# A change to a kernel

A Trainium2 kernel in raw Bass. Each change is traced through the code before it is run; then its result is given, and at the end why.

## The inputs

From the reference program:

~~~python
D_MODEL = 1024
BATCH = 1
SEQ = 256
DEPTH = 2
MLA_HEADS = 6
MLA_Q_RANK = 384
MLA_KV_RANK = 256
MLA_NOPE = 64
MLA_ROPE = 32
MLA_QK = MLA_NOPE + MLA_ROPE
MLA_V = 64
DIFF_HEADS = 4
DIFF_QK = 64
DIFF_V = 2 * DIFF_QK
GQA_HEADS = 6
GQA_KV_HEADS = 2
GQA_GROUP = GQA_HEADS // GQA_KV_HEADS
GQA_DIM = 64
GRID_W = 64
Q_BLOCK = 128
ROPE_THETA = 10000.0
EPS = 1e-6
FFN_HIDDEN = -(-(8 * D_MODEL) // (3 * 256)) * 256
IN_SIZES = [
    MLA_Q_RANK, MLA_KV_RANK, MLA_ROPE,
    DIFF_HEADS * 2 * DIFF_QK, DIFF_HEADS * 2 * DIFF_QK, DIFF_HEADS * DIFF_V,
    GQA_HEADS * GQA_DIM, GQA_KV_HEADS * GQA_DIM, GQA_KV_HEADS * GQA_DIM,
]
IN_WIDTH = sum(IN_SIZES)
IN_OFFSETS = [int(v) for v in np.cumsum(IN_SIZES)[:-1]]
MIX_WIDTH = MLA_HEADS * MLA_V + DIFF_HEADS * DIFF_V + GQA_HEADS * GQA_DIM
HEAD_DIM = 64
NA_HEADS = 8
NA_WIDTH = NA_HEADS * HEAD_DIM
NA_KH_MAX = 8
NA_KW = 16
NA_QCOLS = 16
NA_KCOLS = NA_QCOLS + NA_KW
SW_HEADS = 8
SW_KV_HEADS = 2
SW_WINDOW = 128
def setup_inputs(seed=0):
    out = dict(first_inputs(seed))
    for name, value in second_inputs(seed + 1).items():
        if name != "x":
            out[name + "_2"] = value
    return out
def setup_inputs(seed=0):
    import zlib
    import numpy as np
    out = dict(_drawn_inputs(seed))
    spreads = {}
    factors = {'mla_q_norm': 8.0,
     'mla_kv_norm': 8.0,
     'mla_q_gain': 8.0,
     'mla_k_gain': 8.0,
     'diff_q_gain': 4.109,
     'diff_k_gain': 3.832,
     'diff_out_gain': 4.325,
     'gqa_q_gain': 8.0,
     'gqa_k_gain': 8.0,
     'ffn_norm': 3.022,
     'emb_ln_g_2': 7.748,
     'emb_ln_b_2': 7.743,
     'b_gate_2': 34.288,
     'na_rpb_2': 8.0,
     'sw_sink_2': 64.0}
    for name, (base, spread) in spreads.items():
        noise = np.random.default_rng([zlib.crc32(name.encode()), seed]).standard_normal(out[name].shape)
        drawn = base * np.exp(spread * noise) if base else spread * noise
        out[name] = __import__('jax').numpy.asarray(drawn.astype(out[name].dtype))
    for name, factor in factors.items():
        out[name] = (out[name] * factor).astype(out[name].dtype)
    return out
~~~

## The kernel

This version passes the check below. Parts that the changes do not touch are left out, as marked.

~~~python
import math
from contextlib import ExitStack
import numpy as np
import concourse.bass as bass
from concourse import mybir
F32 = mybir.dt.float32
F32R = mybir.dt.float32r
I32 = mybir.dt.int32
U32 = mybir.dt.uint32
ALU = mybir.AluOpType
ACT = mybir.ActivationFunctionType
AX = mybir.AxisListType
P = 128
S = 256
TB = S // P
D = 1024
# ... lines 17 to 23 stand in the diff
MH, MQR, MKVR, MNOPE, MROPE, MV = 6, 384, 256, 64, 32, 64
MQK = MNOPE + MROPE
DH, DQ = 4, 64
DV = 2 * DQ
GH, GKV, GD = 6, 2, 64
C_CQ, C_CKV = 0, MQR
C_KR = C_CKV + MKVR
C_DQ = C_KR + MROPE
C_DK = C_DQ + 2 * DH * DQ
C_GQ = C_DK + 2 * DH * DQ
C_GK = C_GQ + GH * GD
C_GV = C_GK + GKV * GD
C_DV = C_GV + GKV * GD
W_IN1 = C_DV + DH * DV
MIX = MH * MV + DH * DV + GH * GD
O_ORDER = [3, 4, 5, 6, 0, 1, 2, 7, 8, 9]
FF1 = 2816
HD = 64
NH, SH, SKV = 8, 8, 2
W_NA = NH * HD
W_QKV2 = 3 * W_NA + SH * HD + 2 * SKV * HD
C_QS = 3 * W_NA
# ... lines 46 to 48 left out
GRID_W = 64
# ... lines 50 to 54 left out
HALF = GROUP // 2
# ... lines 56 to 60 left out
def chunks_in1():
    return [(C_CQ, MQR), (C_CKV, MKVR + MROPE), (C_DQ, 2 * DH * DQ), (C_DK, 2 * DH * DQ), (C_DV, DH * DV),
            (C_GQ, GH * GD), (C_GK, 2 * GKV * GD)]
# ... lines 64 to 76 left out
N_NA = W_NA // P
# ... lines 78 to 108 left out
A_END = A_T3 + TB * DV
N_QK1 = 2 * DH + GH // GKV + 1
N_QK = N_QK1 + 2 * MH - 2 * DH
# ... lines 112 to 114 left out
B_SS = B_G + TB * 2 * D
# ... lines 116 to 120 left out
B_BT = B_SS + 2 * TB * S
NBT = 5
N_RS = 84
# ... lines 124 to 150 left out
    def at(self, d=0):
# ... lines 152 to 160 left out
def wait(e, sem, value):
    if not isinstance(value, int) or value > 0:
        e.wait_ge(sem, value)
# ... lines 164 to 171 left out
def build(nc, A):
    ctx = ExitStack()
    with ctx:
# ... lines 175 to 181 left out
        X = sb("X", [P, TB, D])
# ... lines 183 to 190 left out
        qk_t = sb("qk_t", [P, N_QK, S], F32R)
        qk_l = sb("qk_l", [P, N_QK, S], F32R)
        PP = sb("PP", [P, 2, TB, S])
# ... lines 194 to 202 left out
        bank = [ctx.enter_context(nc.psum_tensor(f"bank{i}", [P, 512], F32)) for i in range(8)]
# ... lines 204 to 210 left out
        SS = arena[:, B_SS:B_BT].rearrange("p (b t n) -> p b t n", b=2, t=TB)
        BT = arena[:, B_BT:B_T].rearrange("p (b t n) -> p b t n", b=NBT, t=TB)
        OT_hi, OT_lo = qk_t[:, 0:2 * N_NA, :], qk_l[:, 0:2 * N_NA, :]
# ... lines 214 to 217 left out
        YE_hi = qk_t[:, 0:D // S, :].rearrange("p b n -> p (b n)")
        YE_lo = qk_t[:, D // S:2 * D // S, :].rearrange("p b n -> p (b n)")
        SET = qk_t[:, 2 * D // S:2 * D // S + 4, :]
        XT = [halves_at[:, i, :, :] for i in range(2)]
        SE2 = picks_at[:, :, :]
        x_sets = [(x_hi, x_lo), (qk_l[:, 0:KD, :], qk_l[:, KD:2 * KD, :])]
# ... lines 224 to 228 left out
        BG = PP[:, :, :, :].rearrange("p b t n -> p (b t n)")
        BG2 = PT[:, :, :, :].rearrange("p b t n -> p (b t n)")
        t1, t2 = BG, BG2
        sc_mla = arena[:, A_MLA:A_T3]
        t3 = arena[:, A_T3:A_END]
        hT_hi, hT_lo = x_hi[:, KD:KD + 2, :], x_lo[:, KD:KD + 2, :]
        at = [0]
        def sm(n):
            at[0] += n
            assert at[0] <= SMALL
            return small[:, at[0] - n:at[0]]
        half_c = sm(64)
        ms, rs = sm(N_RS), sm(N_RS)
        ssx, ssk = sm(2), sm(2)
# ... lines 243 to 248 stand in the diff
        dv, ev, w0, w1 = sm(2), sm(2), sm(2), sm(2)
        CW, POS = sm(2 * XW), sm(2 * XW)
        MSK = sm(16)
        oh0, oh1, tmp8 = sm(16), sm(16), sm(16)
        cntm = sm(8)
        cw_in, cw_slot, cw_pair = sm(4), sm(4), sm(4)
        og_col = sm(1)
        eps_c = sm(1)
        kr1, kr2 = sm(TB * MROPE), sm(TB * MROPE)
        iota8 = sm(8)
# ... lines 259 to 265 left out
        w_used = sem("w_used")
# ... lines 267 to 290 left out
        acc_dve = sem("acc_dve")
# ... lines 292 to 294 left out
        qk_lo = sem("qk_lo")
        s_full = sem("s_full")
        mx_done = sem("mx_done")
        p_ready = sem("p_ready")
        pt_full = sem("pt_full")
# ... lines 300 to 340 left out
        def split_hi(e, st, d):
# ... lines 342 to 344 left out
            wait(e, w_used, st.done(d) - SPLIT)
# ... lines 346 to 372 left out
            def link(self, ins):
                ins.then_inc(dve_step, 1)
                self.chain.n += 1
                self.e.wait_ge(dve_step, self.chain.at())
# ... lines 377 to 393 left out
        def mm3(pe, out, xh, xl, wh, wl, first, last):
            pe.matmul(out, xh, wh, start=first, stop=False)
            pe.matmul(out, xh, wl, start=False, stop=False)
            return pe.matmul(out, xl, wh, start=False, stop=last)
        def tp_stage(E, src, blocks, k0, gain=None, parts=1, banks=(4, 5, 6, 7), between=None):
            e = E.e
            E.pairs = (blocks + 1) // 2
            for b0 in range(0, blocks, 2):
                nb = min(2, blocks - b0)
                if E.kind == "pe":
                    e.wait_ge(tp_src, E.src.at(1 + b0 * parts // blocks))
                pb = bank[banks[E.tp.n % len(banks)]][:, 0:nb * S]
                if E.kind == "pe":
                    wait(e, tp_lo, E.tp.at(1 - len(banks)))
# ... lines 408 to 412 left out
                elif E.kind == "act":
# ... lines 414 to 416 left out
                    else:
                        for b in range(nb):
                            i = nc.scalar.activation(x_hi[:, k0 + b0 + b, :], pb[:, b * S:(b + 1) * S], ACT.Copy,
                                                     scale=gain[:, b0 + b:b0 + b + 1])
# ... lines 421 to 439 left out
        def rsqrt(E, at, n):
            if E.kind == "pool":
                E.e.wait_ge(ms_ready, E.rs.at(1))
                r = slice(at, at + n)
                E.e.tensor_tensor(rs[:, r], ms[:, r], half_c[:, 0:n], ALU.pow).then_inc(rs_ready, 1)
            E.rs.n += 1
        def need_rs(E, n=None):
            E.e.wait_ge(rs_ready, E.rs.at() if n is None else n)
# ... lines 448 to 452 left out
        def row_scale(E, eps):
            if E.kind == "pool":
                e = E.e
                e.wait_ge(sq_done, E.xr.at(1))
                e.tensor_scalar(msx, ssx, 1.0 / D, eps, ALU.mult, ALU.add).then_inc(msx_done, 1)
# ... lines 458 to 462 left out
        def norm_transposes(E, gain, banks, first=False):
# ... lines 464 to 466 left out
        def gemm_cols(E, width, evac_act, evac_dve, fresh=False, aside=None, kn=KD, b=None):
# ... lines 468 to 473 left out
            if E.kind == "pe":
                wait(e, acc_act, E.acc.at(1 - 2))
                wait(e, acc_dve, E.acc.at(1 - 2))
# ... lines 477 to 495 left out
            if E.kind == "dve":
                e.wait_ge(w_used, E.st.done(-1))
                evac_dve(bank[b + 1]).then_inc(acc_dve, 1)
            E.acc.n += 1
        def gemm_rows(E, nh, k0, b0=0):
# ... lines 501 to 512 left out
        def scalar_rows(E, fn, b0=0):
# ... lines 514 to 551 left out
        def unit(E, bk, dst, srcs, w=P, scale=1.0, gains=None, lag=1):
# ... lines 553 to 557 left out
            if E.kind == "pe":
                wait(e, qk_lo, E.qk.at(1 - lag))
# ... lines 560 to 563 left out
            if E.kind == "act":
                e.wait_ge(qk_full, E.qk.at(1))
                if gains is None:
                    i = nc.scalar.mul(hi, p3, scale)
                else:
                    for b in range(nb):
                        i = nc.scalar.activation(hi[:, b, :], p3[:, b, :], ACT.Copy, scale=gains[:, b:b + 1])
                i.then_inc(qk_hi, 1)
            if E.kind == "dve":
                e.wait_ge(qk_hi, E.qk.at(1))
                if gains is None:
                    i = e.scalar_tensor_tensor(lo, p3, scale, hi.bitcast(F32), ALU.mult, ALU.subtract)
# ... lines 576 to 579 left out
                i.then_inc(qk_lo, 1)
# ... lines 581 to 583 left out
        def attention(E, maps, aside, act_copies=False, units=None, lag=1):
            e = E.e
            M = len(maps)
# ... lines 587 to 592 left out
            def copy(m):
                g = E.map.at(m)
                e.wait_ge(pt_full, g + 1)
                wait(e, o_full, g + 1 - 2)
                src = bank[2][:, :].rearrange("p (k n) -> p k n", k=TB)
                if E.kind == "act":
                    nc.scalar.copy(PT[:, m % 2, :, :], src).then_inc(pt_act, 1)
                else:
                    e.tensor_copy(PT[:, m % 2, :, :], src).then_inc(pt_dve, 1)
            values = E.acc.at()
            for step in range(M + lag + 1):
                m = step - lag
                if 0 <= m < M and E.kind == "act" and by_act(m):
                    copy(m)
# ... lines 607 to 656 stand in the diff
                if 0 <= m < M:
                    g = E.map.at(m)
                    tbk = bank[2]
                    if E.kind == "pe":
                        e.wait_ge(p_ready, g + 1)
                        if m:
                            e.wait_ge(*copied(m - 1))
                        wait(e, qk_lo, E.b2)
                        for kb in range(TB):
                            for tb in range(TB):
                                i = e.transpose(tbk[:, kb * S + tb * P:kb * S + (tb + 1) * P],
                                                PP[:, m % 2, tb, kb * P:(kb + 1) * P], ident[:, :])
                        i.then_inc(pt_full, 1)
# ... lines 670 to 672 left out
                if 0 <= m < M:
                    a = maps[m]
                    g = E.map.at(m)
                    w = a["width"]
                    ob = O_BANK
                    sc2 = slice(2 * (m % 4), 2 * (m % 4) + 2)
                    if E.kind == "pe":
                        if m == 0:
                            wait(e, acc_act, values)
                            wait(e, acc_dve, values)
                        e.wait_ge(*copied(m))
                        wait(e, o_done, g)
                        for tb in range(TB):
                            for kb in range(TB):
                                i = e.matmul(ob[:, tb * w:(tb + 1) * w], PT[:, m % 2, kb, tb * P:(tb + 1) * P],
# ... lines 688 to 695 stand in the diff
                        e.wait_ge(o_full, g + 1)
# ... lines 697 to 705 stand in the diff
                if units and not units(step, True):
                    units(step)
                aside(step)
                if units and units(step, True):
                    if E.kind == "pe" and step < M + lag:
                        e.wait_ge(*copied(step - lag))
                    units(step)
            E.pa.n += sum(by_act(m) for m in range(M))
            E.pd.n += sum(not by_act(m) for m in range(M))
            E.map.n += M
        def paired_attention(E, maps, aside, pairs_before):
            e = E.e
            M = len(maps)
            def copied(m):
                return (pt_act, E.pa.at(m // 2 + 1)) if m % 2 == 0 else (pt_dve, E.pd.at(m // 2 + 1))
            def copy(m):
                e.wait_ge(pt_full, E.map.at(m) + 1)
                wait(e, ot_full, pairs_before + m // 2)
                src = bank[2][:, :].rearrange("p (k n) -> p k n", k=TB)
                if E.kind == "act":
                    nc.scalar.copy(PT[:, m % 2, :, :], src).then_inc(pt_act, 1)
                else:
                    e.tensor_copy(PT[:, m % 2, :, :], src).then_inc(pt_dve, 1)
            def scores(two, m):
                for i, a in enumerate(two):
                    e.wait_ge(a.get("made", qk_lo), a["ready"]())
                wait(e, mx_done, E.map.at(m))
                for tb in range(TB):
                    t = slice(tb * P, (tb + 1) * P)
                    for step in range(3):
                        for i, a in enumerate(two):
                            (qb, q0, q1), (kb, k0, k1) = a["q"], a["k"]
                            q = (qk_l if step == 2 else qk_t)[q0:q1, qb, t]
                            k = (qk_l if step == 1 else qk_t)[k0:k1, kb, :]
                            x = e.matmul(bank[i][:, tb * S:(tb + 1) * S], q, k, start=step == 0, stop=step == 2)
                            if tb == TB - 1 and step == 2:
                                x.then_inc(s_full, 1)
            for step in range(M + 2):
# ... lines 744 to 746 left out
                if m < M:
                    a = maps[m]
                    g = E.map.at(m)
                    sc2 = slice(2 * (m % 4), 2 * (m % 4) + 2)
                    if E.kind == "pe" and m % 2 == 0:
                        scores(maps[m:m + 2], m)
                    if E.kind == "dve":
                        e.wait_ge(s_full, g + 1)
                        a["bias_wait"](E)
                        wait(e, p_ready, g + 1 - 2)
# ... lines 757 to 761 left out
                        i.then_inc(mx_done, 1)
                    if E.kind == "act":
                        e.wait_ge(mx_done, g + 1)
                        wait(e, pt_full, g + 1 - 2)
                        if "sink" in a:
                            nc.scalar.activation(esink[:, sc2], negm[:, sc2], ACT.Exp, bias=a["sink"], scale=1.0)
                        for tb in range(TB):
                            j = 2 * (m % 4) + tb
                            i = nc.scalar.activation(PP[:, m % 2, tb, :], SS[:, m % 2, tb, :], ACT.Exp,
                                                     bias=negm[:, j:j + 1], scale=-1.0,
                                                     accum_out=psum_[:, j:j + 1])
                        i.then_inc(p_ready, 1)
                    if E.kind == "dve":
                        if m % 2 == 0 and m:
                            copy(m - 1)
                        e.wait_ge(p_ready, g + 1)
# ... lines 778 to 786 left out
                if 0 <= m < M:
                    if E.kind == "pe":
# ... lines 789 to 795 left out
                        i.then_inc(pt_full, 1)
                    if E.kind == "dve" and m == M - 1:
                        copy(m)
                if step >= 3 and step % 2 == 1:
# ... lines 800 to 802 left out
                    if E.kind == "pe":
                        e.wait_ge(*copied(2 * p))
                        e.wait_ge(*copied(2 * p + 1))
                        wait(e, ot_lo, n - 2)
# ... lines 807 to 835 left out
        def first_layer(E, l):
# ... lines 837 to 840 left out
            at_q, at_k, at_g = 0, TB * nd, 2 * TB * nd
            at_l = at_g + TB * ng
            at_m = at_l + 4
            at_d = at_m + 2 * TB * MH
            assert at_d + TB * DH <= N_RS
            rows_made = {}
            nq, nk = MQR // P, MKVR // P
            gg = GH // GKV
            b_gq, b_cq = 2 * nd // 2, 2 * nd // 2 + gg + 1
# ... lines 850 to 859 left out
            def rotate(part, c, f, at):
# ... lines 861 to 872 left out
                if part == 1 and c == C_DQ:
                    rows_made["diff"] = E.rs.at()
                    if E.kind == "dve":
                        E.link(crossed(E, x, 8, f, [(0, DQ)], z, 0))
                        E.link(e.tensor_tensor(x, x, over_heads(CT[:, :, f:f + DQ], 8), ALU.mult))
                        e.tensor_tensor(x, x, z, ALU.add).then_inc(qk_src, 1)
# ... lines 879 to 887 left out
            def latent_squares(part):
# ... lines 889 to 902 left out
                if part == 1:
                    if E.kind == "dve":
                        e.wait_ge(hs_done, E.hs.at())
                        e.tensor_scalar(ms[:, at_l:at_l + 4], ms[:, at_l:at_l + 4], 1.0, EPS, ALU.mult,
                                        ALU.add).then_inc(ms_ready, 1)
                    rsqrt(E, at_l, 4)
                    rows_made["latent"] = E.rs.at()
            def latent_blocks(which):
                if E.kind == "pe" and which == 0:
                    e.wait_ge(tp_lo, E.tp.at())
                    e.wait_ge(acc_act, E.acc.at())
                    e.wait_ge(acc_dve, E.acc.at())
# ... lines 915 to 926 left out
            def gain_column():
                if E.kind == "pe":
                    e.wait_ge(tab_in, (l + 1) * 48)
                    e.wait_ge(qk_lo, E.qk.at())
# ... lines 931 to 945 left out
            def latent_rows(kn, n, b0, tiles, dst, j, aside):
                if E.kind == "act":
                    need_rs(E, rows_made["latent"])
                if E.kind == "pe":
                    e.wait_ge(qk_lo, E.qk.at())
                    if b0 == 4:
                        wait(e, acc_act, E.acc.at(-1))
                        wait(e, acc_dve, E.acc.at(-1))
# ... lines 954 to 974 left out
                if E.kind == "dve":
                    i.then_inc(acc_dve, 1)
# ... lines 977 to 995 left out
            def beside_dv(hx):
                if hx == 1 and E.kind == "pe":
                    e.wait_ge(acc_act, E.acc.at())
                    e.wait_ge(acc_dve, E.acc.at())
                if hx:
                    diff_blocks(hx // 3 * 2, hx % 2)
            def tables(part):
# ... lines 1003 to 1014 left out
                if E.kind == "act" and part == 2:
                    e.wait_ge(lam_sum, l + 1)
                    nc.scalar.activation(lame[:, :], lamv[:, :], ACT.Exp).then_inc(lam_exp, 1)
# ... lines 1018 to 1039 left out
            def place(n):
                return b_cq + n if b_cq + n < N_QK else b_cq + n - N_QK
            def latent_heads(step):
# ... lines 1043 to 1081 left out
                if step == 4 and E.kind == "dve":
                    need_rs(E, rows_made["mla"])
                    e.tensor_tensor(k4[:, :, :, 0:MNOPE], heads_view(yk, MH, MNOPE), scales(at_mk, MH, MNOPE), ALU.mult)
                    kb = kr1.rearrange("p (t h d) -> p t h d", t=TB, h=1)
# ... lines 1086 to 1093 left out
            def grouped(part, c, h, f, at):
# ... lines 1095 to 1107 left out
                if part == 1 and c == C_GQ:
                    rows_made["gqa"] = E.rs.at()
                    if E.kind == "dve":
                        E.link(crossed(E, x, h, f, turns, z, 0))
                        E.link(e.tensor_tensor(x, x, over_heads(CT[:, :, f:f + GD], h), ALU.mult))
                        e.tensor_tensor(x, x, z, ALU.add).then_inc(qk_src, 1)
# ... lines 1114 to 1168 left out
            def out_half(n):
# ... lines 1170 to 1178 left out
                if E.kind == "pe":
                    e.wait_ge(qk_lo, E.qk.at())
                    if n == 0:
                        e.wait_ge(acc_act, E.acc.at())
                        e.wait_ge(acc_dve, E.acc.at())
                E.half_step(use)
            def out_unit(bk, k, n, map_end, scale=1.0, lag=1):
                if E.kind == "pe":
                    e.wait_ge(o_done, E.map.at(map_end))
                unit(E, bk, (x_hi[:, k:k + n, :], x_lo[:, k:k + n, :]), [blk(O, (k + i) * P) for i in range(n)],
                     scale=scale, lag=lag)
            ready, made = {}, {}
            def units(step, ask=False):
                if ask:
                    return step in (15, 17, 19, 21)
                if 6 <= step < 6 + MH:
                    h = step - 6
                    if E.kind == "pe":
                        e.wait_ge(qk_src, made["mla"])
                        if step == 8:
                            e.wait_ge(acc_act, E.acc.at())
                            e.wait_ge(acc_dve, E.acc.at())
                    bk = 6 + step % 2 if step < 8 else 4 + step % 2
                    unit(E, bk, pair_of(place(2 * h), 2, MQK), [blk(QA, h * MQK, MQK), blk(KA, h * MQK, MQK)], w=MQK,
                         lag=2)
                    ready[h] = E.qk.at()
                if step == 11:
                    if E.kind in ("act", "dve"):
                        e.wait_ge(og_done, l + 1)
                    if E.kind == "pe":
                        e.wait_ge(qk_src, made["diff01"])
                        e.wait_ge(acc_act, E.acc.at())
                        e.wait_ge(acc_dve, E.acc.at())
                    out_unit(6, 3, 2, 2 * DH, scale=og_col[:, 0:1], lag=2)
                if step == 12 or step == 13:
                    j = 2 * (step - 12)
                    if E.kind == "pe":
                        e.wait_ge(qk_src, made["gq" if j == 0 else "gk"])
                    unit(E, 4 + step % 2, pair_of(b_gq + j), [blk(H, C_GQ + (j + i) * P) for i in range(2)], lag=2)
                    ready[MH] = E.qk.at()
                if step == 13:
                    if E.kind == "pe":
                        e.wait_ge(qk_src, made["diff23"])
                    out_unit(7, 5, 2, 2 * DH, scale=og_col[:, 0:1], lag=2)
                if step == 15:
                    out_unit(2, 0, 2, 2 * DH + 4)
# ... lines 1225 to 1233 stand in the diff
                    if step == 0 and E.kind == "pe":
                        wait(e, acc_act, E.acc.at())
                        wait(e, acc_dve, E.acc.at())
                    next(gq, None)
                if step in (8, 9, 10):
                    if step == 8 and E.kind == "pe":
                        e.wait_ge(qk_lo, ready[1])
                    next(gkv, None)
                if step >= 14:
                    out_half(step - 14)
                if step < 5:
                    latent_heads(step)
                    made["mla"] = E.qks.at()
                if step in (6, 7, 8):
                    if step == 8:
                        grouped(0, C_GQ, GH, F_GQ, at_g)
                    else:
                        diff_norm(0, step - 6)
                if step == 9:
                    grouped(1, C_GQ, GH, F_GQ, at_g)
                    made["gq"] = E.qks.at()
                    diff_norm(0, 2)
                    made["diff01"] = E.qks.at()
                if step in (10, 11):
                    diff_norm(DH // 2, step - 10)
                if step == 11:
                    grouped(0, C_GK, GKV, F_GK, at_g + TB * GH)
                if step == 12:
                    diff_norm(DH // 2, 2)
                    made["diff23"] = E.qks.at()
                    grouped(1, C_GK, GKV, F_GK, at_g + TB * GH)
# ... lines 1265 to 1288 stand in the diff
                                 out=O[:, :, MH * MV + DH * DV + h * GD:MH * MV + DH * DV + (h + 1) * GD]))
            attention(E, maps, fill, act_copies=True, units=units, lag=2)
            out_unit(2, 9, 1, 0)
            out_half(9)
            if E.kind == "dve":
                e.wait_ge(w_used, E.st.done(-1))
            add_to_x(E, 1.0, bank[4:8])
            norm_transposes(E, colg[:, l, CG_FFN:CG_FFN + KD], (0, 1))
            if l + 1 < LAYERS:
                pool_tables(E, l + 1)
# ... lines 1299 to 1307 left out
        def ffn(E, nc_, tbs, t0=0, hook=None, scaled=False, chain=0, enter=None):
# ... lines 1309 to 1319 left out
            def gu_half(hx, fresh=False, t0=t0, b0=0, free=False, xs=(x_hi, x_lo)):
                def use(wh, wl):
                    for j in range(2):
                        k = 2 * hx + j
                        w = slice(j * 512, (j + 1) * 512)
                        for tb in range(tbs):
                            t = slice(t0 + tb * P, t0 + (tb + 1) * P)
                            i = mm3(e, bank[b0 + tb][:, :], xs[0][:, k, t], xs[1][:, k, t], wh[:, w], wl[:, w],
                                    k == 0, k == KD - 1)
                    return i
                if E.kind == "pe" and hx == 0 and not free:
                    wait(e, h_ready, E.ff.at())
# ... lines 1332 to 1365 left out
            def act_mul(b0=0):
                n = E.ff.at(1)
                if E.kind == "act":
                    e.wait_ge(w_used, E.st.done(-1))
                    for tb in range(tbs):
                        i = nc.scalar.activation(SIL[:, tb, :], bank[b0 + tb][:, 0:FC], ACT.Silu,
                                                 scale=rsx[:, tb:tb + 1] if scaled else 1.0)
# ... lines 1373 to 1532 left out
        def ln_add(E, tb, alpha, banks, landed=None):
# ... lines 1534 to 1546 left out
        def ln_scale(E, tb):
# ... lines 1548 to 1550 left out
            if E.kind == "act":
# ... lines 1552 to 1555 left out
                nc.scalar.activation(msx[:, one], ssx[:, one], ACT.Identity, bias=eps_c,
                                     scale=1.0 / D).then_inc(ln_ms, 1)
# ... lines 1558 to 1567 left out
        def ln_last(E, tb):
            e = E.e
            if E.kind == "dve":
                e.wait_ge(ln_rs, TB * E.ln.at() + tb + 1)
                for c in range(2):
                    w = slice(c * 512, (c + 1) * 512)
                    e.scalar_tensor_tensor(X[:, tb, w], XS[:, tb, w], rsx[:, tb:tb + 1],
                                           GB[:, D + c * 512:D + (c + 1) * 512], ALU.mult, ALU.add).then_inc(
                                               tp_src, 1)
        def tb_blocks(E, tb, banks):
            e = E.e
            t = slice(tb * P, (tb + 1) * P)
            for u in range(2):
# ... lines 1581 to 1583 left out
                if E.kind == "pe":
                    e.wait_ge(tp_src, E.src.at(2 * tb + u + 1))
# ... lines 1586 to 1596 left out
        def crossing(E, alpha, tail, part, routed=False):
# ... lines 1598 to 1611 left out
            if E.kind == "pool":
                e.wait_ge(tp_src, E.src.at(2))
# ... lines 1614 to 1661 left out
        def second_mixer(E, l, enter):
# ... lines 1663 to 1685 left out
            def projected(b0, blk, scale):
                for _ in rows_halves(b0):
                    pass
                if E.kind in ("act", "dve"):
                    if E.kind == "act":
                        e.wait_ge(w_used, E.st.done(-1))
                    for j in range(2):
                        hi, lo = pair_of(blk + 2 * j, 2)
                        src = bank[b0 + j][:, :].rearrange("p (b n) -> p b n", n=S)
                        if E.kind == "act":
                            nc.scalar.mul(hi, src, scale).then_inc(proj_hi, 1)
# ... lines 1697 to 1700 left out
            def token_halves(b0, c, n):
# ... lines 1702 to 1719 left out
                kv = SKV if c == C_QS else 1
# ... lines 1721 to 1726 left out
                if E.kind == "dve":
                    e.tensor_copy(in_order(H2[:, 1, at:at + n]), as_laid(bank[b0 + 1][:, 0:n])).then_inc(acc_dve, 1)
# ... lines 1729 to 1737 left out
            def values_out():
# ... lines 1739 to 1743 left out
                if E.kind == "dve":
                    e.tensor_copy(H2[:, 1, 0:W_NA], bank[5][:, :]).then_inc(acc_dve, 1)
            def gates_out(b0, c):
                if E.kind == "act":
# ... lines 1748 to 1750 left out
                    for j in range(512 // P):
                        b = c * (512 // P) + j
                        nc.scalar.activation(GT[:, b, :], region(b0, j), ACT.Identity,
                                             bias=bcol[:, b:b + 1]).then_inc(gate_raw, 1)
# ... lines 1755 to 1767 left out
            def rotary():
                if E.kind == "dve":
# ... lines 1770 to 1786 left out
                    k0 = W_NA + SH * HD
# ... lines 1788 to 1831 left out
            def gated(j):
# ... lines 1833 to 1835 left out
                if E.kind == "dve":
# ... lines 1837 to 1842 left out
                    e.tensor_tensor(z, z, g, ALU.add).then_inc(yg_src, 1)
# ... lines 1844 to 1880 left out
            def next_half():
# ... lines 1882 to 1886 left out
                if E.kind == "pe":
                    e.wait_ge(bc_done, l + 1)
                    wait(e, acc_act, E.acc.at())
                    wait(e, acc_dve, E.acc.at())
# ... lines 1891 to 1895 left out
                for c in range(4):
                    if E.kind == "pe":
                        e.wait_ge(qk_lo, E.qk.at())
                        wait(e, gate_raw, n_gate + 4 * c - 4)
# ... lines 1900 to 1922 left out
            maps = []
            for h in range(NH):
                p0 = h % 2 * 64
                def bias_wait(E, h=h):
                    E.e.wait_ge(bt_in[h % (NBT - 1)], 16 * (l * (NH // (NBT - 1)) + h // (NBT - 1) + 1))
                j = h // 2
                maps.append(dict(q=(j, p0, p0 + 64), k=(N_NA + j, p0, p0 + 64),
                                 bias=BT[:, h % (NBT - 1)], bias_wait=bias_wait,
                                 v=lambda kb, h=h: H2[:, kb, h * HD:(h + 1) * HD],
                                 made=proj_lo, ready=lambda: n_proj + N_NA))
            for h in range(SH):
                kv, c = h // sg, h % 2 * HD
                maps.append(dict(q=(NH + h // 2, c, c + HD), k=(NH + SH // 2 + kv, c, c + HD),
                                 bias=BT[:, NBT - 1], bias_wait=lambda E: None,
                                 sink=sinkb[:, h:h + 1], nsink=nsinkb[:, h:h + 1],
                                 v=lambda kb, kv=kv: H2[:, kb, W_H2 - P + kv * HD:W_H2 - P + (kv + 1) * HD],
                                 ready=lambda: turned_at[0]))
# ... lines 1940 to 1983 left out
        def moe(E, enter):
# ... lines 1985 to 1991 left out
            if E.kind == "dve":
# ... lines 1993 to 2019 left out
                e.tensor_tensor(MSK, oh0, oh1, ALU.add).then_inc(route, 1)
            if E.kind == "act":
                e.wait_ge(top_done, 1)
                nc.scalar.activation(ev, dv, ACT.Exp).then_inc(exp_done, 1)
# ... lines 2024 to 2060 left out
        def split_tokens(E, tb):
            if E.kind == "act":
                nc.scalar.copy(XT[0][:, tb, :], X[:, tb, :]).then_inc(xt_hi, 1)
# ... lines 2064 to 2114 left out
        def gather_piece(E, p, buf, out=bank[2][:, 2 * P:4 * P], si=None):
# ... lines 2116 to 2144 left out
        def scatter(E, buf, first=False, last=False):
# ... lines 2146 to 2222 left out
                for c in range(2):
                    w = slice(c * 512, (c + 1) * 512)
                    e.wait_ge(ye_hi if c else ye_left_hi, n)
                    e.scalar_tensor_tensor(YE_lo[:, w], bank[4 + c][:, :], cw_slot[:, buf:buf + 1],
                                           YE_hi[:, w].bitcast(F32), ALU.mult, ALU.subtract).then_inc(
                                               ye_ready if c else ye_left, 1)
        def program(E):
            e = E.e
            if E.kind == "act":
                e.wait_ge(first_in, 32)
            if E.kind == "dve":
# ... lines 2234 to 2239 stand in the diff
                e.engine_nop().then_inc(tp_src, 2)
            if E.kind == "pe":
                e.wait_ge(first_in, 32)
            if E.kind == "pool":
                e.wait_ge(half_set, 1)
                e.wait_ge(hi_done, 2)
            pool_tables(E, 0)
            for l in range(LAYERS):
                tail = first_layer(E, l)
            alpha = 1.0
            def entering(tail, alpha):
# ... lines 2251 to 2260 left out
        def pool_tables(E, l):
            if E.kind == "pool":
# ... lines 2263 to 2265 left out
                e.dma_start(rowv, A["rowv"][l:l + 1, :].to_broadcast([P, ROWV])).then_inc(tab_in, 16)
        def pool_ln(E, n):
            if E.kind == "pool":
                e = E.e
                if n:
                    e.wait_ge(tp_src, E.src.at())
# ... lines 2272 to 2274 left out
                e.dma_start(GB, A["lngb"][n:n + 1, :].to_broadcast([P, 2 * D])).then_inc(lnb_in, 16)
        def pool_mixer(E, l):
# ... lines 2277 to 2283 left out
            e.dma_start(sinkb, A["sink"][l:l + 1, :].to_broadcast([P, SH])).then_inc(bg_in, 16)
# ... lines 2285 to 2288 left out
        def pool_bias(E, l, step):
            h = step + NBT - 2
            if E.kind == "pool" and NBT - 1 <= h < NH:
                E.e.wait_ge(mx_done, E.map.at(step))
# ... lines 2293 to 2299 left out
        def _(sp):
            sp.dma_start(X[:, :, :], A["x"].rearrange("(t p) n -> p t n", p=P)).then_inc(x_in, 16)
# ... lines 2302 to 2304 left out
            def load(slot, group, part):
                src = stream[group, :, part * HALF:(part + 1) * HALF]
                if not isinstance(group, int):
                    src = src.rearrange("o p n -> (o p) n")
                sp.dma_start(raw[:, slot, :], src).then_inc(raw_in[slot], 16)
            for h in range(RAW):
                load(h, h // 2, h % 2)
                if h == RAW // 2:
                    for dst, name in consts:
                        src = A[name]
                        if name in ("rotc", "rots"):
                            src = src.rearrange("(t p) n -> p t n", p=P)
                        sp.dma_start(dst, src).then_inc(c_in, 16)
# ... lines 2318 to 2336 left out
            for tb in range(TB):
                for c in range(2):
                    w = slice(c * 512, (c + 1) * 512)
                    sp.wait_ge(tp_src, SOURCES - 3 + 2 * tb + c)
                    sp.dma_start(A["out"].rearrange("(t p) n -> p t n", p=P)[:, tb, w], X[:, tb, w]).then_inc(out_done, 16)
# ... lines 2342 to 2393 left out
def _layout(a):
# ... lines 2395 to 2431 left out
    one, zero = np.ones((S, MNOPE), np.float32), np.zeros((S, MNOPE), np.float32)
# ... lines 2433 to 2447 left out
    first = np.clip(col - kw // 2, 0, GRID_W - kw)[:, None]
# ... lines 2449 to 2460 left out
def kernel(**inputs):
# ... lines 2462 to 2465 left out
    A = {n: nc.dram_tensor("in_" + n, v.shape, mybir.dt.from_np(v.dtype), kind="ExternalInput").ap()
         for n, v in arrays.items()}
    A["out"] = nc.dram_tensor("out_y", (S, D), F32, kind="ExternalOutput").ap()
# ... lines 2469 to 2471 left out
~~~

## The check

Each version is built for the chip and then run in the instruction-level simulator with its race detector on. The run must end, and the outputs must be finite and agree with the reference within bounds. A version can fail by a data race, a semaphore race, a deadlock, NaN or inf, wrong values, a read of memory that it has not written, or a refusal by the build. The simulator fills memory that was never written with NaN and refuses most reads of bytes that still belong to an earlier tile.

## Change 1, to the kernel above

~~~diff
--- before.py
+++ after.py
@@ -17,7 +17,7 @@
 KD = D // P
 LAYERS = 2
 EPS = 1e-6
-SMALL = 768
+SMALL = 864
 XW = 12
 LN_EPS = 1e-5
 ALPHA = (2 * LAYERS) ** 0.25
@@ -243,6 +243,7 @@
         mx, negm, psum_, rsum, esink = sm(8), sm(8), sm(8), sm(8), sm(8)
         lamv, lame, nlam = sm(2), sm(2), sm(1)
         sinkb, nsinkb = sm(8), sm(8)
+        zero, nrs = sm(1), sm(N_RS)
         sx, negmu, msx, rsx = sm(4), sm(2), sm(2), sm(2)
         rotc, rots = sm(TB * ROT), sm(TB * ROT)
         lg, m8, ixf = sm(16), sm(16), sm(16)
@@ -607,50 +608,43 @@
                 m = step
                 if m < M:
                     a = maps[m]
-                    sbk = bank[m % 2]
                     g = E.map.at(m)
                     sc2 = slice(2 * (m % 4), 2 * (m % 4) + 2)
-                    if E.kind == "pe":
-                        wait(e, p_ready, g + 1 - 2)
-                        e.wait_ge(a.get("made", qk_lo), a["ready"]())
-                        (qb, q0, q1), (kb, k0, k1) = a["q"], a["k"]
+                    pair = a.get("pair")
+                    if E.kind == "pe" and pair != 1:
+                        two = maps[m:m + 2] if pair == 0 else [a]
+                        for x in two:
+                            e.wait_ge(qk_lo, x["ready"]())
+                        wait(e, mx_done, g if pair == 0 else g - 1)
                         for tb in range(TB):
                             t = slice(tb * P, (tb + 1) * P)
-                            i = mm3(e, sbk[:, tb * S:(tb + 1) * S], qk_t[q0:q1, qb, t],
-                                    qk_l[q0:q1, qb, t], qk_t[k0:k1, kb, :], qk_l[k0:k1, kb, :],
-                                    True, True)
-                        i.then_inc(s_full, 1)
+                            for part in range(3):
+                                for n, x in enumerate(two):
+                                    (qb, q0, q1), (kb, k0, k1) = x["q"], x["k"]
+                                    q = (qk_l if part == 2 else qk_t)[q0:q1, qb, t]
+                                    k = (qk_l if part == 1 else qk_t)[k0:k1, kb, :]
+                                    i = e.matmul(bank[(m + n) % 2][:, tb * S:(tb + 1) * S], q, k,
+                                                 start=part == 0, stop=part == 2)
+                                    if tb == TB - 1 and part == 2:
+                                        i.then_inc(s_full, 1)
                     if E.kind == "dve":
+                        if "norms" in a:
+                            need_rs(E, a["rows_made"]())
+                            E.link(e.tensor_scalar(nrs[:, a["norms"]], rs[:, a["norms"]], -1.0, None, ALU.mult))
                         e.wait_ge(s_full, g + 1)
-                        if "bias" in a:
-                            a["bias_wait"](E)
-                            wait(e, p_ready, g + 1 - 2)
-                            for tb in range(TB):
-                                i = e.tensor_tensor_reduce(SS[:, m % 2, tb, :], sbk[:, tb * S:(tb + 1) * S],
-                                                           a["bias"][:, tb, :], 1.0, -3.0e38, ALU.add, ALU.max,
-                                                           mx[:, 2 * (m % 4) + tb:2 * (m % 4) + tb + 1])
-                            E.link(i)
-                            if "sink" in a:
-                                E.link(e.tensor_scalar(mx[:, sc2], mx[:, sc2], a["sink"], None, ALU.max))
-                        else:
-                            E.link(e.tensor_reduce(mx[:, sc2], sbk[:, :].rearrange("p (t n) -> p t n", t=TB),
-                                                   AX.X, ALU.max))
-                        if "rows" in a:
-                            need_rs(E, a["rows_made"]())
-                            e.scalar_tensor_tensor(negm[:, sc2], mx[:, sc2], -1.0, a["rows"], ALU.mult,
-                                                   ALU.mult).then_inc(mx_done, 1)
-                        else:
-                            e.tensor_scalar(negm[:, sc2], mx[:, sc2], -a["scale"], None, ALU.mult).then_inc(mx_done, 1)
+                        wait(e, pt_full, g + 1 - 2)
+                        for tb in range(TB):
+                            j = 2 * (m % 4) + tb
+                            i = e.tensor_tensor_reduce(PP[:, m % 2, tb, :], bank[m % 2][:, tb * S:(tb + 1) * S],
+                                                       zero.to_broadcast([P, S]), a["rows"][:, tb:tb + 1], 3.0e38,
+                                                       ALU.add, ALU.min, negm[:, j:j + 1])
+                        i.then_inc(mx_done, 1)
                     if E.kind == "act":
                         e.wait_ge(mx_done, g + 1)
-                        wait(e, pt_full, g + 1 - 2)
-                        if "sink" in a:
-                            nc.scalar.activation(esink[:, sc2], negm[:, sc2], ACT.Exp, bias=a["sink"], scale=1.0)
                         for tb in range(TB):
-                            src = SS[:, m % 2, tb, :] if "bias" in a else sbk[:, tb * S:(tb + 1) * S]
                             j = 2 * (m % 4) + tb
-                            i = nc.scalar.activation(PP[:, m % 2, tb, :], src, ACT.Exp, bias=negm[:, j:j + 1],
-                                                     scale=a["rows"][:, tb:tb + 1] if "rows" in a else a["scale"],
+                            i = nc.scalar.activation(PP[:, m % 2, tb, :], PP[:, m % 2, tb, :], ACT.Exp,
+                                                     bias=negm[:, j:j + 1], scale=-1.0,
                                                      accum_out=psum_[:, j:j + 1])
                         i.then_inc(p_ready, 1)
                 m = step - lag
@@ -688,8 +682,7 @@
                                              a["v"](kb), start=kb == 0, stop=kb == TB - 1)
                         i.then_inc(o_full, 1)
                     if E.kind == "dve":
-                        if "sink" in a:
-                            E.link(e.tensor_tensor(psum_[:, sc2], psum_[:, sc2], esink[:, sc2], ALU.add))
+                        e.wait_ge(p_ready, g + 1)
                         E.link(e.reciprocal(rsum[:, sc2], psum_[:, sc2]))
                         if a.get("minus"):
                             E.link(e.tensor_scalar(rsum[:, sc2], rsum[:, sc2], nlam[:, 0:1], None, ALU.mult))
@@ -697,9 +690,10 @@
                         src = ob[:, 0:TB * w].rearrange("p (t n) -> p t n", t=TB)
                         r = rsum[:, sc2].unsqueeze(2).to_broadcast([P, TB, w])
                         if a.get("minus"):
-                            tt = t3[:, 0:TB * w].rearrange("p (t n) -> p t n", t=TB)
-                            E.link(e.tensor_tensor(tt, src, r, ALU.mult))
-                            i = e.tensor_tensor(a["out"], a["out"], tt, ALU.add)
+                            for tb in range(TB):
+                                j = 2 * (m % 4) + tb
+                                i = e.scalar_tensor_tensor(a["out"][:, tb], src[:, tb], rsum[:, j:j + 1],
+                                                           a["out"][:, tb], ALU.mult, ALU.add)
                         else:
                             i = e.tensor_tensor(a["out"], src, r, ALU.mult)
                         i.then_inc(o_done, 1)
@@ -1225,9 +1219,9 @@
                 if step == 17:
                     out_unit(2, 2, 1, 2 * DH + 6)
                 if step == 19:
-                    out_unit(2, 7, 1, 2 * DH + 8)
+                    out_unit(2, 7, 1, 2 * DH + 9)
                 if step == 21:
-                    out_unit(2, 8, 1, 2 * DH + 10)
+                    out_unit(2, 8, 1, 2 * DH + 11)
             gq, gkv = column_halves(5, 4), column_halves(6, 6)
             def fill(step):
                 if step in (0, 2, 4, 6, 7):
@@ -1265,24 +1259,28 @@
                     grouped(2, C_GK, GKV, F_GK, at_g + TB * GH)
                     made["gk"] = E.qks.at()
             def rows(at, n):
-                return rs[:, at:at + n + 1:n]
+                return nrs[:, at:at + n + 1:n]
+            def first(h, at, n):
+                return dict(norms=slice(at, at + n)) if h == 0 else {}
             maps = []
             for h in range(DH):
                 for c in range(2):
                     o = MH * MV + h * DV
-                    maps.append(dict(q=(h, c * 64, c * 64 + 64), k=(DH + h, c * 64, c * 64 + 64),
+                    maps.append(dict(pair=c, **first(2 * h + c, at_q, 2 * TB * DH),
+                                     q=(h, c * 64, c * 64 + 64), k=(DH + h, c * 64, c * 64 + 64),
                                      rows=rows(at_q + 2 * h + c, 2 * DH), rows_made=lambda: rows_made["diff"],
                                      width=DV, minus=c == 1, ready=lambda h=h: diff_ready[h // 2],
                                      v=lambda kb, h=h: H[:, kb, C_DV + h * DV:C_DV + (h + 1) * DV],
                                      out=O[:, :, o:o + DV]))
             for h in range(MH):
-                maps.append(dict(q=(place(2 * h), 0, MQK), k=(place(2 * h + 1), 0, MQK), rows=rows(at_m + h, MH), rows_made=lambda: rows_made["mla"], width=MV,
+                maps.append(dict(**first(h, at_m, TB * MH), q=(place(2 * h), 0, MQK), k=(place(2 * h + 1), 0, MQK), rows=rows(at_m + h, MH), rows_made=lambda: rows_made["mla"], width=MV,
                                  ready=lambda h=h: ready[h],
                                  v=lambda kb, h=h: KV[:, kb, h * P + MNOPE:(h + 1) * P],
                                  out=O[:, :, h * MV:(h + 1) * MV]))
-            for h in range(GH):
-                kv = h // gg
-                maps.append(dict(q=(b_gq + h % gg, kv * 64, kv * 64 + 64), k=(b_gq + gg, kv * 64, kv * 64 + 64),
+            for i in range(GH):
+                kv = i % GKV
+                h = kv * gg + i // GKV
+                maps.append(dict(pair=kv, **first(i, at_g, TB * GH), q=(b_gq + h % gg, kv * 64, kv * 64 + 64), k=(b_gq + gg, kv * 64, kv * 64 + 64),
                                  rows=rows(at_g + 2 * (h % gg) + kv, GH), rows_made=lambda: rows_made["gqa"],
                                  width=GD, ready=lambda: ready[MH],
                                  v=lambda kb, kv=kv: H[:, kb, C_GV + kv * GD:C_GV + (kv + 1) * GD],
@@ -2234,6 +2232,7 @@
                 e.memset(half_c, -0.5).then_inc(half_set, 1)
                 e.wait_ge(half_set, 1)
                 e.memset(eps_c, LN_EPS)
+                e.memset(zero, 0.0)
                 E.link(e.memset(ms, 1.0))
                 e.wait_ge(first_in, 32)
                 e.wait_ge(x_in, 16)
~~~

### Trace

1. The hunks in order.
 - `SMALL` goes from 768 to 864.
 - `zero` (1 column) and `nrs` (84) are taken from `small`.
 - The score block of `attention` changes. PE writes banks 0 and 1, in pairs where `pair == 0`, and waits on `mx_done`. DVE writes `PP` and `negm` by `tensor_tensor_reduce`. ACT exponentiates `PP` in place.
 - DVE gains `e.wait_ge(p_ready, g + 1)` and loses the sink add.
 - The `minus` path becomes two `scalar_tensor_tensor`, without `t3`.
 - Two `out_unit` counts become 17 and 19.
 - `rows` reads `nrs`, `first` adds `norms`, and the grouped heads are reordered.
 - `zero` is memset.

2. Space. The passing columns fit in 768, and 85 more give at most 853, under 864. The 96 columns cost 384 bytes per partition. The SBUF total cannot be formed from the printed lines, and the growth is small.

3. New names. `e.memset(zero, 0.0)` is on DVE and is followed by `E.link(e.memset(ms, 1.0))`. Only DVE reads `zero`, and much later. `nrs` is written by `E.link(e.tensor_scalar(nrs[...], rs[...], -1.0, ...))` after `need_rs`.
 - Do the slices cover every read? Difference heads: `slice(0, 16)`, read at `2h+c` and `2h+c+8`, largest 15.
 - MLA: 12 columns from `at_m`, read at `at_m+h` and `+6`.
 - Grouped: 12 from `at_g`, read at `2*(h%3)+kv` and `+6`, largest 11.
 - `norms` sits on maps 0, 8 and 14, the first of each family. `rows_made["mla"]` is set in `latent_heads`, which runs for steps below 5. `rows_made["gqa"]` is set at step 9, before step 14. Every column is written, and `E.link` makes DVE wait before it is read.

4. Arithmetic. With `zero` added and the score multiplied by `-r`, `PP` holds `-r*s` and `negm` holds its minimum, which is `-max(r*s)`. ACT then computes `exp(-1.0*PP + negm)`, that is `exp(r*s - max)`, as before. This takes the scale as applied before the reduction. The printed half of `paired_attention` agrees: it uses `bias=negm`, `scale=-1.0` on `SS`.
 - Operands: the bank is the only PSUM input, `zero` and the [P,1] scale are in SBUF, and the output is SBUF. The Trainium skill's page on VectorE allows a [P,1] operand as a scalar. Whether this builder call takes one as its scale is not printed, so a small doubt stays.

5. PE and the score banks. Base count 0.
 - m=0: pair 0, scores of maps 0 and 1 into banks 0 and 1, `s_full` 1 then 2.
 - m=1: PE skips.
 - m=2: waits `mx_done >= 2`, so DVE has read both banks.
 - m=8: single, waits `mx_done >= 7`, so map 6, the last reader of bank 0, is done.
 - m=13: waits 12, so map 11 is done with bank 1.
 - m=14: waits 14, so map 13 is done. m=18: waits 18, so map 17 is done.
 - ACT no longer reads these banks, so dropping `p_ready` here loses nothing. Each half-bank group finishes before the other half's `start` clears the bits, and the two interleaved groups lie in different banks. This is also the row-tile condition of the Trainium skill's PSUM page.
 - `ready` for both members of a pair is the same entry: `diff_ready[h // 2]` or `ready[MH]`.

6. Does the early write of bank 1 meet an earlier user? Formerly map 1 was scored at step 1, after `fill(0)` had PE wait `acc_act` and `acc_dve`. Now bank 1 is written at step 0 behind `qk_lo >= diff_ready[0]`. Bank 0 was already written at step 0 in the passing code, but bank 1 may have had a different last user. The banks of the DV columns and of `diff_blocks` are in lines left out. This remains unproved, and nothing printed shows bank 1 still in use.

7. `PP`. DVE waits `pt_full >= g - 1`: for m=2, count 1, so the transposes of map 0 are done. Those waited for `p_ready`, so ACT's exponent of map 0 is done too. ACT reads after `mx_done >= g + 1`, and PE transposes after `p_ready`. In place, each element reads and writes its own address. `PP` also backs `BG` and `t1`; their uses before step 0 are not printed.

8. Can the new waits form a cycle? Take step 10, lag 2. PE waits for `mx_done` of map 8, then transposes map 8 after `p_ready` 9 and the copy of map 7. DVE at step 10 waits for `s_full` 11 and `pt_full` 9, both issued by PE at step 10 before anything that needs DVE's later step-10 work. The copy of map 7 belongs to step 9. At step 14 PE needs `mx_done` 14 from DVE's step 13, whose `pt_full` wait is 12, given by PE at step 13. Each of these waits points back or to work that PE issues in the same step without needing DVE's later work of that step, so no cycle is seen. At the end, steps 20 to 22 only drain maps 18 and 19.

9. `psum_` and `negm` rotate over four slots. For map m, DVE at step m-2 has waited `p_ready` for m-4 before it rewrites `negm`. ACT writes `psum_` after `mx_done` of map m, which DVE issues after the reciprocal of m-4. The new `p_ready` wait covers the reciprocal's read.

10. The `minus` path. `a["out"][:, tb]` is [P,128], `src[:, tb]` is PSUM, and `rsum[:, j:j+1]` was linked after the `nlam` product. Each `tb` touches its own row of `O`, and linked DVE instructions lie between the previous map's `o_done` write and this read. Only the last instruction increments `o_done`, once per map as before.

11. Reordering. Maps 14 to 19 carry heads 0, 3, 1, 4, 2, 5. Block 7 of `O` starts at column 896 and holds heads 0 and 1, maps 14 and 16, so `o_done >= 17` is right. Block 8 holds heads 2 and 3, maps 18 and 15, so 19 is right. Map 16 finishes at step 18, before step 19; map 18 at step 20, before step 21. Block 9 waits for all maps. The values, output and row columns follow `h` and `kv`, and the value lambda binds `kv=kv`.

12. Weighing. No printed line shows a certain fault. The riskiest new access is DVE's write of `PP`, closed by `wait(e, pt_full, g + 1 - 2)`. Behind it come bank 1 at step 0 and the pointer scale, both resting on unseen lines. The forecast is that the version passes; if it fails, a data race on bank 1 is likeliest, then a refusal by the build.

Verdict before the run: it passes the check (chance of passing: 73 in 100).

### Result

The version failed with a data race.

~~~text
PsumBankConflict: PSUM bank conflict (core 0): PE WRITE(bank1) and the earlier DVE READ(bank1) both use PSUM bank 1, partitions 0-31, and nothing orders them: the earlier instruction is DVE instruction #84 and engine PE is only synchronized with DVE instructions through #82.
Prior Instruction I-23827 : DVE TensorScalarPtr wait:S[w_used]>=25 out=[dt.float32@arena_set+5184:[[11328, 128], [1, 512]]] in=[dt.float32@bank1_set:[[512, 128], [1, 512]], dt.float32@small_set+391:[[864, 128], [1, 1]]] op0=AluOpType.mult reverse0=False op1=AluOpType.bypass reverse1=False apply_transpose=False is_tensor_scalar_addr=False is_scalar_tensor_tensor=False is_tensor_tensor_scan=False negate_second_output=False  update:S[acc_dve]++1
Current Instruction I-2701 :  PE Matmult out=[dt.float32@bank1_set:[[512, 128], [1, 256]]] in=[dt.float32r@qk_t_set+263168:[[4096, 64], [1, 256]], dt.float32r@qk_t_set+262144:[[4096, 64], [1, 128]]] start_tensor_calc=True stop_tensor_calc=False tile_size=(64, 128) tile_position=(64, 0) 
~~~

## Trying a fix

Step 6 left this open: PE's map 1 score matmul overwrites bank 1 while DVE's `acc_dve` evacuation (#84, I-23827) may still read it, and PE knows DVE only to #82. The `values` waits, as `fill(0)` takes them, must precede the paired matmuls.

~~~diff
--- before.py
+++ after.py
@@ -616,4 +616,7 @@
                         for x in two:
                             e.wait_ge(qk_lo, x["ready"]())
+                        if m == 0:
+                            wait(e, acc_act, values)
+                            wait(e, acc_dve, values)
                         wait(e, mx_done, g if pair == 0 else g - 1)
                         for tb in range(TB):
~~~

`values` is taken after every evacuation issued before attention, so it counts #84 and orders its read before the first write of bank 1. The same two waits already stand in `fill(0)` a few lines later in PE's order, and DVE and ACT need no score to reach those evacuations, so no cycle is expected. Likely remaining risks are a fault hidden by this one: DVE's early write of `PP`, or the numbers from the pointer scale. Chance of passing: 85 in 100.

The patched version passed the check.

The pass confirms that ordering bank 1's evacuations before the first pair cures the fault; the patched version was not run on a chip. The first scores can no longer overlap pending evacuations. The message asks only for order after DVE, so the `acc_act` wait may be spare. `fill(0)` takes the same wait later in step 0. Later pairs are guarded by `mx_done`, and no printed line shows another place to mend.

## Why change 1 failed

By the Trainium skill's PSUM page, accesses by two engines to one bank and quadrant need a semaphore between them. Before the change, bank 1 was first scored at step 1, after PE had run the two evacuation waits of `fill(0)` at step 0. On a chip (not run), overlap would raise `PSUM_COLLISION` and spoil the read, and an earlier write would replace the projection.

The trace in hindsight. Step 6 reached the place and let it go: "nothing printed shows bank 1 still in use". It had already named the protection lost, but left open whether `qk_lo >= diff_ready[0]` was enough.

Printed code spoke against that. `evac_dve(bank[b + 1]).then_inc(acc_dve, 1)` shows DVE draining the second bank of a pair under `acc_dve`, not `qk_lo`. The waits on `values` in the value matmul and on `E.acc.at()` in `fill(0)` show that evacuations may be pending when `attention` starts. The value of `b` for that call is not printed, so bank 1 itself could only be suspected.

Step 12 then ranked this race as the likeliest failure yet forecast a pass. Its other doubt, the pointer scale of `tensor_tensor_reduce`, was no fault: the patched version keeps it and passes.

Steps 9 and 11 also place the value products at `step - lag`. The loop `range(M + lag + 1)` and the repeated `if 0 <= m < M:` after lines left out point to one step later, so map 16 would likely finish at step 19 and map 18 at step 21. The conclusions stand: the units of steps 19 and 21 run after the value block, and the value block of map m-4, at step m-1, still precedes the rewrite of its slot at step m. By the same reading, step 8 was too narrow in saying that steps 20 to 22 only drain maps 18 and 19: step 20 would also hold the value product of map 17. Its conclusion that no wait forms a cycle is unaffected.

To carry over. When pairing moves a PSUM write to an earlier step, list the waits that its engine executed between the new place and the old one. For each one that ordered the write after an earlier use of that bank, such as a wait that counts its evacuations, check that it, or another wait that gives the same order, still comes before the write.
